# A change to a kernel

A Trainium2 kernel in raw Bass. Each change is traced through the code before it is run; then its result is given, and at the end why.

## The inputs

From the reference program:

~~~python
D_MODEL = 1024
BATCH = 1
SEQ = 512
DEPTH = 2
CHUNK = 64
N_EVEN = (DEPTH + 1) // 2
N_ODD = DEPTH // 2
GLA_HEADS = 4
GLA_DK = 64
GLA_DV = 128
GLA_GATE_RANK = 16
GLA_TAU = 16.0
SWA_Q_HEADS = 8
SWA_KV_HEADS = 2
SWA_HEAD_DIM = 64
SWA_WINDOW = 128
SWA_WINDOW_CHUNKS = SWA_WINDOW // CHUNK
ROPE_THETA = 10000.0
GDN_HEADS = 8
GDN_DK = 128
GDN_DV = 128
CONV_K = 4
CONV_CH = 2 * GDN_HEADS * GDN_DK + GDN_HEADS * GDN_DV
D_FF = ((8 * D_MODEL + 3 * 256 - 1) // (3 * 256)) * 256
ALPHA = (2 * DEPTH) ** 0.25
BETA_INIT = (8 * DEPTH) ** -0.25
LN_EPS = 1e-5
RMS_EPS = 1e-6
EVEN_WIDTHS = (GLA_HEADS * GLA_DK, GLA_HEADS * GLA_DK, GLA_HEADS * GLA_DV, GLA_GATE_RANK,
               GLA_HEADS * GLA_DV, SWA_Q_HEADS * SWA_HEAD_DIM, SWA_KV_HEADS * SWA_HEAD_DIM,
               SWA_KV_HEADS * SWA_HEAD_DIM)
EVEN_IN = sum(EVEN_WIDTHS)
EVEN_MIX = GLA_HEADS * GLA_DV + SWA_Q_HEADS * SWA_HEAD_DIM
ODD_WIDTHS = (CONV_CH, GDN_HEADS, GDN_HEADS, GDN_HEADS * GDN_DV)
def setup_inputs(seed: int = 0) -> dict:
    key = jax.random.key(seed)
    ks = jax.random.split(key, 24)
    f32 = jnp.float32
    nrm = lambda kk, shape, scale: jax.random.normal(kk, shape, f32) * scale
    dt0 = jnp.exp(jax.random.uniform(ks[10], (N_ODD, GDN_HEADS), f32, math.log(1e-3), math.log(1e-1)))
    return {
        'x': nrm(ks[0], (BATCH, SEQ, D_MODEL), 1.0),
        'ev_w_in': nrm(ks[1], (N_EVEN, D_MODEL, EVEN_IN), D_MODEL ** -0.5),
        'ev_gla_w_a2': nrm(ks[2], (N_EVEN, GLA_GATE_RANK, GLA_HEADS * GLA_DK), GLA_GATE_RANK ** -0.5),
        'ev_gla_b_a': nrm(ks[3], (N_EVEN, GLA_HEADS * GLA_DK), 0.1),
        'ev_gla_norm_g': 1.0 + nrm(ks[4], (N_EVEN, GLA_HEADS * GLA_DV), 0.02),
        'ev_swa_sinks': nrm(ks[5], (N_EVEN, SWA_Q_HEADS), 1.0),
        'ev_w_out': nrm(ks[6], (N_EVEN, EVEN_MIX, D_MODEL), BETA_INIT * EVEN_MIX ** -0.5),
        'od_w_in': nrm(ks[7], (N_ODD, D_MODEL, ODD_IN), D_MODEL ** -0.5),
        'od_conv_w': nrm(ks[8], (N_ODD, CONV_K, CONV_CH), CONV_K ** -0.5),
        'od_a_log': jnp.log(jax.random.uniform(ks[9], (N_ODD, GDN_HEADS), f32, 1.0, 16.0)),
        'od_dt_bias': dt0 + jnp.log(-jnp.expm1(-dt0)),
        'od_norm_g': 1.0 + nrm(ks[11], (N_ODD, GDN_DV), 0.02),
        'od_w_out': nrm(ks[12], (N_ODD, ODD_MIX, D_MODEL), BETA_INIT * ODD_MIX ** -0.5),
        'ffn_w_gate': nrm(ks[13], (DEPTH, D_MODEL, D_FF), D_MODEL ** -0.5),
        'ffn_w_up': nrm(ks[14], (DEPTH, D_MODEL, D_FF), D_MODEL ** -0.5),
        'ffn_w_down': nrm(ks[15], (DEPTH, D_FF, D_MODEL), BETA_INIT * D_FF ** -0.5),
        'ln1_g': 1.0 + nrm(ks[16], (DEPTH, D_MODEL), 0.02),
        'ln1_b': nrm(ks[17], (DEPTH, D_MODEL), 0.02),
        'ln2_g': 1.0 + nrm(ks[18], (DEPTH, D_MODEL), 0.02),
        'ln2_b': nrm(ks[19], (DEPTH, D_MODEL), 0.02),
    }
def setup_inputs(seed=0):
    import zlib
    import numpy as np
    out = dict(_drawn_inputs(seed))
    spreads = {}
    factors = {'ev_gla_w_a2': 3.332,
     'ev_gla_b_a': 8.0,
     'ev_gla_norm_g': 8.0,
     'ev_swa_sinks': 8.0,
     'od_norm_g': 67.017}
    for name, (base, spread) in spreads.items():
        noise = np.random.default_rng([zlib.crc32(name.encode()), seed]).standard_normal(out[name].shape)
        drawn = base * np.exp(spread * noise) if base else spread * noise
        out[name] = jnp.asarray(drawn.astype(out[name].dtype))
    for name, factor in factors.items():
        out[name] = (out[name] * factor).astype(out[name].dtype)
    return out
~~~

## The kernel

This version passes the check below. Parts that the changes do not touch are left out, as marked.

~~~python
from contextlib import ExitStack
import numpy as np
import concourse.bass as bass
from concourse import mybir
F32 = mybir.dt.float32
F32R = mybir.dt.float32r
I32 = mybir.dt.int32
ALU = mybir.AluOpType
ACT = mybir.ActivationFunctionType
AX = mybir.AxisListType.X
P = 128
D = 1024
SEQ = 512
NT = SEQ // P
KD = D // P
CH = 64
# ... lines 17 to 23 left out
QH, KVH, HD = 8, 2, 64
RH = HD // 2
GDN_H = 8
# ... lines 27 to 41 left out
SB = 32
# ... lines 43 to 71 left out
def weight_plan(A):
    blocks = []
    def add(name, w, k0, nk, c0, width):
        view = w[k0 * P:(k0 + nk) * P, c0:c0 + width].rearrange("(k p) n -> p k n", p=P)
        blocks.append((name, k0, nk, width, view))
    def add_tm(name, w, kt, c0, width):
        k0 = 0
        while k0 < kt:
            nk = (kt - k0) % 4 or 4
# ... lines 81 to 88 left out
        for half in range(2):
# ... lines 90 to 96 left out
    for half in range(2):
        add_tm(("mix", 0, half), A["ev_w_out"][0], KD, half * 512, 512)
    ffn(0)
    for part, c0 in ((1, OK0), (0, OQ0), (2, OV0)):
        for n in range(0, KD, 2):
            add(("conv", part * KD + n), od, 0, KD, c0 + n * P, 256)
    for half in range(2):
        add_tm(("og", half), od, KD, OG0 + half * 512, 512)
    for half in range(2):
        add_tm(("mix", 1, half), A["od_w_out"][0], KD, half * 512, 512)
# ... lines 107 to 112 left out
CONV_ORDER = [part * KD + n for part in (1, 0, 2) for n in range(KD)]
FILLERS = {(0, -1): ("og", 0, 0), (0, 0): ("og", 0, 1), (0, 1): ("og", 0, 2), (0, 2): ("og", 0, 3),
           (1, 1): ("og", 1, 0), (1, 3): ("og", 1, 1), (2, 1): ("og", 1, 2), (2, 3): ("og", 1, 3),
           (3, 1): ("mix", 1, 0, 0), (3, 3): ("mix", 1, 0, 1)}
TAIL_FILLERS = {0: [("mix", 0, 0, 0), ("mix", 0, 0, 1)], 1: [("mix", 1, 0, 2)]}
FILLED = set(FILLERS.values()) | set(TAIL_FILLERS[0]) | set(TAIL_FILLERS[1])
OG_ORDER = [FILLERS[k] for k in sorted(FILLERS) if FILLERS[k][0] == "og"]
# ... lines 120 to 130 stand in the diff
    u += [("gq", 0), ("gq", 1), ("gk", 0), ("gk", 1), ("ga",)]
    for t in tiles:
        u += [("qT", t), ("kT", t)]
    u += [("a2", 0), ("a2", 1)] + [("gv", t) for t in tiles]
    for t in tiles:
        u += [("score", t, 0), ("score", t, 1), ("kd", t), ("gr", t), ("gattn", t), ("gstate", t, 0), ("gout", t),
              ("gstate", t, 1), ("probT", t, 0), ("probT", t, 1), ("sout", t)]
        if t:
# ... lines 139 to 150 stand in the diff
        if i == DECAY_AT:
            u.append(("decay",))
        if i == ROWS32_AT:
# ... lines 154 to 158 left out
    for t in tiles:
# ... lines 160 to 170 left out
        u += [("oT", 1, t - 1, 0), ("oT", 1, t - 1, 1)] if t else []
        u += [("ds", t, 64)]
        u += both("o", "u") if t else both("u", "o")
# ... lines 174 to 185 stand in the diff
        elif key == FILLERS[0, -1]:
            ring, turn = [0, 1, 2, 3, 6, 7, 4, 5], 0
        if key in held:
# ... lines 189 to 195 left out
def trunk_kernel(nc, A, out):
# ... lines 197 to 203 left out
    with ctx:
# ... lines 205 to 216 left out
        x_hi = sb("x_hi", [P, KD, SEQ], F32R)
        x_lo = sb("x_lo", [P, KD, SEQ], F32R)
        x_at = here[0]
        x_tm = sb("x_tm", [P, NT, D])
        x_fm = sb("x_fm", [P, KD, SEQ], at=x_at)
        eye = sb("eye", [P, P])
        small0 = here[0]
        lnc = sb("lnc", [P, 66])
# ... lines 225 to 292 left out
        f_ab = sb("f_ab", [P, 4, SEQ])
# ... lines 294 to 308 left out
        ba_fm = sb("ba_fm", [P, SEQ], at=here[0])
# ... lines 310 to 317 left out
        OO = sb("OO", [P, GDN_H, P])
# ... lines 319 to 328 left out
        t_dram = nc.dram_tensor("t_blocks", (P, SB, 2, SB), F32).ap()
# ... lines 330 to 347 left out
        def bank(key):
            return banks[slot[key][0]]
        def full(e, key):
            if e is nc.vector or e is nc.scalar:
                e.drain()
            e.wait_ge(bank_full[slot[key][0]], slot[key][1] + 1)
        def taken(e, key):
            e.wait_ge(bank_taken[slot[key][0]], slot[key][1] + 1)
        def take(ins, key):
            ins.then_inc(bank_taken[slot[key][0]], 1)
        def pieces(b):
            _, _, nk, width, _v = blocks[b]
            n = nk if b == 0 else 2
            return [slice(i * nk // n * width, (i + 1) * nk // n * width) for i in range(n)]
# ... lines 362 to 367 left out
                e.wait_ge(w_lo_ready, split_count(b, i))
        def low_weights_all(e, b):
# ... lines 370 to 375 stand in the diff
            last = b + 1 == NB or blocks[b + 1][0] != name
            if name[0] in ("og", "gr"):
                key = max((*name, t) for t in range(NT))
                block_end.append((bank_full[slot[key][0]], slot[key][1] + 1))
            elif not last:
                count += 1
                block_end.append((w_used, count))
            else:
                key = {"skv": ("skv", NT - 1), "sq": ("sq", NT - 1), "gv": ("gv", NT - 1), "gr": ("gr", NT - 1),
                       "gq": ("gq", 1), "gk": ("gk", 1)}.get(name[0])
                if name[0] in ("gate", "up"):
                    key = (name[0], name[1], name[2] + 1)
                elif name[0] == "conv":
                    key = ("conv", name[1] + 1)
                elif key is None:
# ... lines 391 to 412 left out
        tile_cols = [slice(t * P, (t + 1) * P) for t in range(NT)]
# ... lines 414 to 416 left out
        def _(sp):
            def load_block(b):
                name, k0, nk, width, view = blocks[b]
# ... lines 420 to 427 left out
            sp.dma_start(eye[:, :], A["c_eye"]).then_inc(s["eye_landed"], 16)
# ... lines 429 to 440 left out
            for dst, src in small:
                sp.dma_start(dst, src).then_inc(consts, 16)
# ... lines 443 to 462 left out
            sp.dma_start(x_tm[:, :, :], A["x"][0].rearrange("(t p) d -> p t d", p=P)).then_inc(s["x_landed"], 16)
# ... lines 464 to 489 left out
            def load_blocks(t):
# ... lines 491 to 494 left out
                for q in range(P // SB):
                    src = t_dram[q * SB + t * GDN_H:q * SB + (t + 1) * GDN_H, :, :, :].rearrange("h i a c -> i h a c")
                    sp.dma_start(blocks_in[q * SB:(q + 1) * SB, :, :, :], src).then_inc(s["blocks_landed"], 16)
# ... lines 498 to 502 left out
            load_until(first_block[("gate", 1, 0)] + 1)
# ... lines 504 to 509 left out
            for t in range(NT):
                for h in range(2):
                    c = slice(h * 512, (h + 1) * 512)
                    sp.wait_ge(y_half[t][h], 1)
                    sp.dma_start(out[0, t * P:(t + 1) * P, c], x_tm[:, t, c]).then_inc(s["out_sent"], 16)
            sp.wait_ge(s["out_sent"], 16 * 2 * NT)
        @block_.gpsimd
        def _(pool):
            def split_lo(b):
                for i, c in enumerate(pieces(b)):
# ... lines 520 to 530 stand in the diff
            pool.memset(q_pad[:, :, :], 0.0).then_inc(zeroed, 1)
            pool.memset(g_at[:, :, :], 0.0).then_inc(zeroed, 1)
            pool.memset(g_S[:, :, :, :], 0.0).then_inc(zeroed, 1)
# ... lines 534 to 536 left out
            affine, turned = {}, {}
            for i, name in ((1, ("gate", 0, 0)), (2, ("conv", KD)), (3, ("gate", 1, 0))):
                turned[first_block[name]] = i
                for t in range(NT):
                    affine[first_block[name] + 1 + t] = (i, t)
            def gate_times_norm(place, t):
                name = FILLERS.get((t, place))
                if name is not None and name[0] == "og":
# ... lines 545 to 563 left out
            def delta_rule():
                pool.wait_ge(consts, 16 * (N_CONST + N_CONST_ODD))
                pool.wait_ge(s["x_affine"], 4 * NT)
                for t in range(NT):
# ... lines 568 to 590 left out
                    for name in (("og", 1), ("mix", 1, 0)):
# ... lines 592 to 595 left out
            for b in range(2, NB):
                if first_block[("og", 1)] <= b < first_block[("mix", 1, 1)]:
                    continue
                split_lo(b)
                if b == first_block[("gr",)] + 1:
                    for t in range(NT):
# ... lines 602 to 613 stand in the diff
                    pool.wait_ge(s["x_affine"], n + 1)
                    pool.tensor_tensor(x_tm[:, t, :], x_tm[:, t, :], ln_rows[:, 1, :], ALU.add)\
                        .then_inc(s["x_affine"], 1)
# ... lines 617 to 619 left out
        def _(act):
            steps = [0]
            split = [0]
            def link(ins):
                steps[0] += 1
                ins.then_inc(s["act_step"], 1)
                act.wait_ge(s["act_step"], steps[0])
            def split_to(b):
                while split[0] <= min(b, NB - 1):
                    i = split[0]
                    act.wait_ge(w_landed[i % 2], 16 * (i // 2 + i % 2))
                    if i >= 2:
                        act.wait_ge(*block_end[i - 2])
                        low_weights_all(act, i - 2)
# ... lines 634 to 645 stand in the diff
            def round_o(layer, t):
                for i in range(2):
                    full(act, ("oT", layer, t, i))
                    act.activation(x_hi[:, 4 * i:4 * i + 4, tile_cols[t]], fm4(("oT", layer, t, i)),
                                   ACT.Copy).then_inc(s["o_hi_ready"], 1)
            def ffn(layer):
                for f in range(0, KF, 2):
                    b = first_block[("gate", layer, f)]
                    split_to(b + 1)
                    for j in range(2):
                        full(act, ("gate", layer, f + j))
                        if f:
                            taken(act, ("up", layer, f + j - 2))
                        take(act.activation(f_ab[:, j, :], bank(("gate", layer, f + j))[:, :], ACT.Silu),
                             ("gate", layer, f + j))
                    split_to(b + 2)
                    for j in range(2):
                        taken(act, ("up", layer, f + j))
                        act.activation(h_hi[:, f + j, :], f_ab[:, 2 + j, :], ACT.Copy).then_inc(s["h_hi_ready"], 1)
# ... lines 665 to 667 left out
            _, _, nk, width, view = blocks[0]
            for kk, c in enumerate(pieces(0)):
                act.dma_start(w_raw[:, 0, c], view[:, kk, :]).then_inc(w_first[kk], 16)
            act.wait_ge(s["warm_ready"], 1)
            act.activation(rstd[:, 0:1], warm[:, 0:1].bitcast(F32), ACT.Copy)
            def round_first(k):
                act.wait_ge(x_fm_landed[k], 16)
                act.activation(x_hi[:, k, :], x_fm[:, k, :], ACT.Copy).then_inc(s["x_hi_ready"], 1)
            for kk, c in enumerate(pieces(0)):
                act.wait_ge(w_first[kk], 16)
                act.activation(w_hi[:, 0, c], w_raw[:, 0, c], ACT.Copy).then_inc(s["w_first_hi"], 1)
# ... lines 679 to 711 left out
            act.activation(g_e[:, :, :], g_e[:, :, :], ACT.Ln, bias=1.0).then_inc(s["a2_exp"], 1)
            act.wait_ge(s["g_scan"], 2)
            act.activation(g_e[:, :, :], g_B[:, :, :], ACT.Exp, scale=1.0 / TAU).then_inc(s["g_exp"], 1)
            act.wait_ge(s["g_gate"], 1)
            act.activation(s_p[:, :, :], s_p[:, :, :], ACT.Exp, scale=1.0 / TAU).then_inc(s["g_exp"], 1)
            act.wait_ge(s["k_decayed"], 1)
            act.activation(s_p[:, :, :], g_B[:, :, :], ACT.Exp, scale=-1.0 / TAU).then_inc(s["g_exp"], 1)
# ... lines 719 to 723 left out
            for t in range(NT):
# ... lines 725 to 732 left out
                take(act.activation(g_r[:, t, :], bank(("gr", t))[:, :], ACT.Silu), ("gr", t))
                if t == NT - 1:
                    split_to(first_block[("mix", 0, 0)])
                for g in range(KVH):
                    full(act, ("probT", t, g))
                    take(act.activation(s_pT[:, g, :], bank(("probT", t, g))[:, :], ACT.Copy), ("probT", t, g))
                if t == NT - 1:
                    split_to(first_block[("mix", 0, 0)] + 1)
                act.wait_ge(s["o_var"], t + 1)
                act.activation(g_var[:, :], g_var[:, :], ACT.Sqrt, scale=1.0 / GDV, bias=eps[:, 0:1])\
                   .then_inc(s["o_rstd"], 1)
                if t:
                    round_o(0, t - 1)
            round_o(0, NT - 1)
# ... lines 747 to 764 stand in the diff
                act.activation(qkv[:, n, :], conv_acc(i), ACT.Silu).then_inc(s["conv_silu"], 1)
            for i, n in enumerate(CONV_ORDER):
                split_to(first_block[("conv", n - n % 2)] + 1)
                full(act, ("conv", n))
                act.activation(conv_acc(i), bank(("conv", n))[:, :], ACT.Copy,
                               scale=convw[:, 9 * KD + n:9 * KD + n + 1]).then_inc(s["conv_raw"], 1)
                if i:
                    silu_conv(i - 1)
                if i == 1:
                    low_part_there(act, 2, KD - 2)
                    low_part_there(act, 2, KD - 1)
# ... lines 776 to 801 left out
                if i == ROWS_FROM:
                    act.wait_ge(s["a_blk_in"], 16 * (P // SB))
                    for j in range(2):
                        taken(act, last_before_blocks[j])
                        act.activation(a_blk[j], a_in[:, 16 * j:16 * j + 16, :], ACT.Copy).then_inc(s["a_blk_ready"], 1)
# ... lines 807 to 814 left out
            act.activation(rq[:, :, :], ssq[:, 1, :, :], ACT.Sqrt, bias=eps[:, 1:2]).then_inc(s["rn_ready"], 1)
# ... lines 816 to 825 left out
            for t in range(NT):
# ... lines 827 to 849 left out
                take(act.activation(SS[0:HALF, :, HALF:P], by_head(("ds", t, 64), 0, HALF, HALF), ACT.Copy), ("ds", t, 64))
# ... lines 851 to 853 left out
                for hg in range(2):
                    full(act, ("u", t, hg))
                    take(act.activation(EE[:, hsl[hg], :], fm4(("u", t, hg)), ACT.Copy), ("u", t, hg))
# ... lines 857 to 863 left out
                    act.activation(M1[:, hsl[hg], :], OO[:, hsl[hg], :], ACT.Square).then_inc(s["o_sq"], 1)
            output_rstd(NT - 1)
            round_o(1, NT - 1)
# ... lines 867 to 875 stand in the diff
        @block_.vector
        def _(dve):
            steps = [0]
            def link(ins):
                steps[0] += 1
                ins.then_inc(s["dve_step"], 1)
                dve.wait_ge(s["dve_step"], steps[0])
            def k4(key):
                return bank(key)[:, :].rearrange("p (k n) -> p k n", k=4)
            def across(col, n):
# ... lines 886 to 906 stand in the diff
                    cols = x_hi[:, 4 * i:4 * i + 4, tile_cols[t]].bitcast(F32)
                    take(dve.tensor_tensor(x_lo[:, 4 * i:4 * i + 4, tile_cols[t]], k4(("oT", layer, t, i)), cols,
                                           ALU.subtract), ("oT", layer, t, i))
            def layer_norm(i, group, layer):
                def normalise(t):
                    dve.wait_ge(s["ln_stat"], NT * (i - 1) + t + 1)
                    link(dve.reciprocal(rstd[:, t:t + 1], rstd[:, t:t + 1]))
                    if i == 4:
                        dve.wait_ge(s["ln_landed"], 32 * 4)
                        for h in range(2):
                            c = slice(h * 512, (h + 1) * 512)
                            dve.scalar_tensor_tensor(x_tm[:, t, c], x_tm[:, t, c], mv[:, t, 0:1], ln_rows[:, 0, c],
                                                     ALU.subtract, ALU.mult).then_inc(y_ready[t], 1)
                        for h in range(2):
                            c = slice(h * 512, (h + 1) * 512)
                            dve.wait_ge(y_ready[t], h + 1)
                            dve.scalar_tensor_tensor(x_tm[:, t, c], x_tm[:, t, c], rstd[:, t:t + 1], ln_rows[:, 1, c],
                                                     ALU.mult, ALU.add).then_inc(y_half[t][h], 1)
                        return
                    dve.tensor_scalar(x_tm[:, t, :], x_tm[:, t, :], mv[:, t, 0:1], rstd[:, t:t + 1],
                                      ALU.subtract, ALU.mult).then_inc(s["z_norm"], 1)
                for half in range(2):
                    for t in range(NT):
                        if (group, layer, half, t) not in FILLED:
                            add_sublayer(i, group, layer, half, t)
                        if half:
# ... lines 933 to 944 stand in the diff
                    dve.wait_ge(s["x_affine"], 2 * NT * (i - 2) + 2 * (t + 1))
                else:
                    dve.wait_ge(s["x_landed"], 16)
                full(dve, key)
                cols = x_tm[:, t, half * 512:(half + 1) * 512]
                take(dve.scalar_tensor_tensor(cols, cols, ALPHA, bank(key)[:, :], ALU.mult, ALU.add), key)
                taken(dve, key)
                dve.bn_stats(stats[:, t, half, :], cols).then_inc(s["half_stats"], 1)
            def ffn(layer):
                for f in range(KF):
                    n = layer * KF + f
                    taken(dve, ("gate", layer, f))
                    full(dve, ("up", layer, f))
                    take(dve.tensor_tensor(f_ab[:, 2 + f % 2, :], bank(("up", layer, f))[:, :], f_ab[:, f % 2, :],
                                           ALU.mult), ("up", layer, f))
                    dve.wait_ge(s["h_hi_ready"], n + 1)
                    dve.tensor_tensor(h_lo[:, f, :], f_ab[:, 2 + f % 2, :], h_hi[:, f, :].bitcast(F32), ALU.subtract)\
# ... lines 962 to 964 left out
            for k in range(KD):
# ... lines 966 to 970 left out
                dve.wait_ge(s["x_hi_ready"], k + 1)
                dve.tensor_tensor(x_lo[:, k, :], x_fm[:, k, :], x_hi[:, k, :].bitcast(F32), ALU.subtract)\
                   .then_inc(s[("x_lo_even", "x_lo_odd")[k % 2]], 1)
# ... lines 974 to 991 left out
            for t in range(NT):
                dve.wait_ge(s["sv_copied"], t + 1)
                even = k_pad[:, t, :, :].rearrange("p (g e) c -> p g e c", e=2)
                src = bank(("skv", t))[:, 0:KVH * HD].rearrange("p (h d) -> p h d", h=KVH)
# ... lines 996 to 1034 left out
            for t in range(NT):
# ... lines 1036 to 1051 left out
                for c in range(2):
# ... lines 1053 to 1055 left out
                    for h in range(GH):
                        rows = slice((h % 2) * GDK, (h % 2 + 1) * GDK)
                        col = (2 * t + c + 1) * CH - 1
# ... lines 1059 to 1079 left out
                dve.tensor_reduce(g_var[:, :], heads4(sq), AX, ALU.add).then_inc(s["o_var"], 1)
# ... lines 1081 to 1088 left out
                take(dve.tensor_tensor(o_tm[:, t % 2, 512:D].rearrange("p (h n) -> p h n", h=QH),
                                       bank(key)[:, :].rearrange("p (h n) -> p h n", h=QH),
                                       across(s_den[:, :], HD), ALU.mult), key)
                if t:
                    round_o(0, t - 1)
            for key in TAIL_FILLERS[0]:
# ... lines 1095 to 1104 stand in the diff
                flat = col.rearrange("p t h -> p (t h)")
                return flat.unsqueeze(2).broadcast_to([P, flat.shape[1], SB])
            def bank16(key):
                return bank(key)[:, :].rearrange("p (m c) -> p m c", c=SB)
            def square_sums(name, which):
                for j in range(2):
# ... lines 1111 to 1113 left out
                    link(dve.tensor_reduce(ssq[:, which, 2 * j:2 * j + 2, :].rearrange("p t h -> p (t h)"), tmp, AX, ALU.add))
            def solve_row(r):
# ... lines 1116 to 1120 left out
                link(dve.tensor_reduce(t_blkT[:, 0:r, r], prod, AX, ALU.add))
# ... lines 1122 to 1132 left out
            for i, n in enumerate(CONV_ORDER):
# ... lines 1134 to 1146 left out
                    take(dve.tensor_copy(ba_fm[:, :], bank(("ba_fm",))[:, :]), ("ba_fm",))
# ... lines 1148 to 1162 left out
                if i == DECAY_AT:
                    full(dve, ("decay",))
                    dve.tensor_copy(dec_rows[:, :], bank(("decay",))[0:TH, 4 * TH:4 * TH + P]).then_inc(s["dec_rows_ready"], 1)
# ... lines 1166 to 1176 left out
                if i == ROWS32_AT:
                    for j in range(2):
                        full(dve, ("dr32", j))
                        part = decay32[:, 16 * j:16 * j + 16, :]
# ... lines 1181 to 1183 left out
                if i == GRAM_FROM + KD - 1:
# ... lines 1185 to 1194 left out
                    for j in range(2):
                        taken(dve, ("gr32", j))
                        part = a32[:, 16 * j:16 * j + 16, :]
# ... lines 1198 to 1222 left out
            def out_square_sum(t):
                for hg in range(2):
                    dve.wait_ge(s["o_sq"], 2 * t + hg + 1)
                    dve.tensor_reduce(oms[:, hsl[hg]], M1[:, hsl[hg], :], AX, ALU.add).then_inc(s["ov_ready"], 1)
# ... lines 1227 to 1231 left out
            for t in range(NT):
# ... lines 1233 to 1304 left out
                for hg in H if t < NT - 1 else ():
                    key = ("kv", t, hg)
                    full(dve, key)
                    if t == 0:
                        take(dve.tensor_copy(ST[:, hsl[hg], :], k4(key)), key)
                        continue
                    for h in range(4 * hg, 4 * hg + 4):
                        ins = dve.scalar_tensor_tensor(ST[:, h, :], ST[:, h, :], edl[:, h:h + 1],
                                                       k4(key)[:, h % 4, :], ALU.mult, ALU.add)
                    take(ins, key)
            out_square_sum(NT - 1)
            for hg in range(2):
                out_scale(NT - 1, hg)
            for key in TAIL_FILLERS[1]:
# ... lines 1319 to 1325 stand in the diff
        def _(pe):
            def fill(key):
                b, nth = slot[key]
                if nth:
                    pe.wait_ge(bank_taken[b], nth)
                return bank(key)
            def done(ins, key):
                ins.then_inc(bank_full[slot[key][0]], 1)
            def mm3(out_ap, st, mv_, start, stop):
                pe.matmul(out_ap, st[0], mv_[0], start=start, stop=False)
                pe.matmul(out_ap, st[0], mv_[1], start=False, stop=False)
                return pe.matmul(out_ap, st[1], mv_[0], start=False, stop=stop)
            def weights_there(b, kk):
                nk, n = blocks[b][2], len(pieces(b))
                if kk % (nk // n) == 0:
                    low_weights(pe, b, kk // (nk // n))
            def weights(b, kk, c0, width):
                n = blocks[b][3]
                at_ = kk * n + c0
                return tuple(w[:, b % 2, at_:at_ + width] for w in (w_hi, w_lo))
            def xcols(k, cols):
                return x_hi[:, k, cols], x_lo[:, k, cols]
            def hcols(k, cols):
# ... lines 1349 to 1362 stand in the diff
                        done(ins, keys[n])
            def few_columns(key, w):
                ps = fill(key)
                quarters = P // SB
                for j, x in enumerate((x_hi, x_lo)):
                    for k in range(KD):
                        q = k % quarters
                        ins = pe.matmul(ps[q * SB:(q + 1) * SB, :], w[:, k, :], x[:, k, :].bitcast(F32),
# ... lines 1371 to 1377 stand in the diff
                    if pair_last and k0 + nk + blocks[b + 1][2] == kt:
                        break
                    steps = [(kk, t) for kk in range(nk) for t in tiles]
                    if in_turn and k0 + nk == kt:
# ... lines 1382 to 1387 stand in the diff
                            waited = kk
                        key = (*name, t)
                        ps = fill(key) if k0 + kk == 0 else bank(key)
                        ins = mm3(ps[:, 0:width], src(k0 + kk, tile_cols[t]), weights(b, kk, 0, width),
                                  k0 + kk == 0, k0 + kk == kt - 1)
                        if k0 + kk == kt - 1:
                            done(ins, key)
                    if k0 + nk < kt:
                        ins.then_inc(w_used, 1)
                    b += 1
                if not pair_last:
                    return
                for t in tiles:
                    for bb in (b, b + 1):
                        _, k0, nk, width, _v = blocks[bb]
                        for kk in range(nk):
                            if t == tiles[0]:
                                weights_there(bb, kk)
                                wait_k(k0 + kk)
                            ins = mm3(bank((*name, t))[:, 0:width], src(k0 + kk, tile_cols[t]),
                                      weights(bb, kk, 0, width), k0 + kk == 0, k0 + kk == kt - 1)
                    done(ins, (*name, t))
            def no_wait(k):
                pass
            def tile_of(key, k0=0, k1=KD):
                b = first_block[key[:-1]]
                if key[0] == "mix" and k0 == 0:
                    for i in range(2):
                        taken(pe, ("oT", key[1], key[-1], i))
                ps = fill(key) if k0 == 0 else bank(key)
                for k in range(k0, k1):
                    weights_there(b + k // 4, k % 4)
                    ins = mm3(ps[:, :], xcols(k, tile_cols[key[-1]]), weights(b + k // 4, k % 4, 0, 512),
                              k == 0, k == KD - 1)
                if k1 == KD:
                    done(ins, key)
# ... lines 1424 to 1437 stand in the diff
                        pe.wait_ge(s["o_even"], t + 1)
                        taken(pe, ("sout", t))
                    else:
                        pe.wait_ge(s["o_odd"], 2 * t + i + 1)
                    ps = fill(("oT", layer, t, i))
                    for j in range(4):
                        k = 4 * i + j
                        src = o_tm[:, t % 2, k * P:(k + 1) * P] if layer == 0 else OO[:, k, :]
                        ins = pe.transpose(ps[:, j * P:(j + 1) * P], src, eye[:, :])
                    done(ins, ("oT", layer, t, i))
            def mix_and_norm(layer):
                def have(k):
# ... lines 1450 to 1457 stand in the diff
                    b = first_block[("gate", layer, f)]
                    fm_block(b, [("gate", layer, f), ("gate", layer, f + 1)], fresh)
                    fm_block(b + 1, [("up", layer, f), ("up", layer, f + 1)])
                def have(k):
# ... lines 1462 to 1468 stand in the diff
            tm_group(("sq",), lambda k: low_part_there(pe, 0, k))
            tm_group(("skv",), no_wait)
            pe.wait_ge(s["eye_landed"], 16)
            pe.wait_ge(consts, 16 * N_CONST)
            for i, (src, n) in enumerate(((vec_rows, 66), (conv_rows, 96))):
                ps = fill(("const", i))
                done(pe.transpose(ps[:, 0:n], src[0:n, :], eye[0:n, 0:n]), ("const", i))
# ... lines 1476 to 1478 left out
            for t in range(NT):
                ps = fill(("qT", t))
                taken(pe, ("sq", t))
                for j in range(4):
                    ins = pe.transpose(ps[:, j * P:(j + 1) * P], q_rot[:, t, j * P:(j + 1) * P], eye[:, :])
                done(ins, ("qT", t))
                ps = fill(("kT", t))
# ... lines 1486 to 1493 left out
            tm_group(("gv",), no_wait)
# ... lines 1495 to 1501 left out
            def across_chunks(t, c, ps, start):
                rows = slice(c * CH, (c + 1) * CH)
                cols = slice(t * P + c * CH, t * P + (c + 1) * CH)
# ... lines 1505 to 1515 left out
            for t in range(NT):
# ... lines 1517 to 1551 left out
                for g in range(KVH):
                    pe.wait_ge(s["s_prob"], KVH * t + g + 1)
                    ps = fill(("probT", t, g))
                    for j in range(4):
                        ins = pe.transpose(ps[:, j * P:(j + 1) * P], s_p[:, g, j * P:(j + 1) * P], eye[:, :])
                    done(ins, ("probT", t, g))
                ps = fill(("sout", t))
# ... lines 1559 to 1567 left out
                done(ins, ("sout", t))
                if t:
                    turn_o(0, t - 1)
            for key in TAIL_FILLERS[0]:
                tile_of(key)
# ... lines 1573 to 1579 stand in the diff
                    ps = fill((name, t // 2)) if h == 0 and t % 2 == 0 else bank((name, t // 2))
                    col = (t % 2 * GDN_H + h) * SB
                    for q in range(P // SB):
                        own = qkv[:, n0 + h, t * P + q * SB:t * P + (q + 1) * SB]
                        ins = pe.matmul(ps[q * SB:(q + 1) * SB, col:col + SB], own, own, start=True, stop=True)
                    if t % 2 and h == KD - 1:
                        done(ins, (name, t // 2))
            fm_block(first_block[("conv", KD)], [("conv", KD), ("conv", KD + 1)], fresh=2)
            for i, n in enumerate(CONV_ORDER):
                b = first_block[("conv", n - n % 2)]
                if i >= 2:
                    ps = fill(("conv", n))
                    for k in range(KD):
                        if n % 2 == 0:
                            weights_there(b, k)
                        ins = mm3(ps[:, :], weights(b, k, (n % 2) * P, P), xcols(k, ALL), k == 0, k == KD - 1)
                    done(ins, ("conv", n))
# ... lines 1597 to 1634 left out
            for t in range(NT):
# ... lines 1636 to 1638 left out
                if t == 0:
                    pe.wait_ge(s["conv_silu"], len(CONV_ORDER))
# ... lines 1641 to 1765 left out
~~~

## The check

Each version is built for the chip and then run in the instruction-level simulator with its race detector on. The run must end, and the outputs must be finite and agree with the reference within bounds. A version can fail by a data race, a semaphore race, a deadlock, NaN or inf, wrong values, a read of memory that it has not written, or a refusal by the build. The simulator fills memory that was never written with NaN and refuses most reads of bytes that still belong to an earlier tile.

## Change 1, to the kernel above

~~~diff
--- before.py
+++ after.py
@@ -120,11 +120,14 @@
 def unit_plan():
     u = []
     tiles = range(NT)
-    def ln(i):
-        u.extend(("xT", i, k) for k in range(KD))
+    def turned(i, half):
+        u.extend(("xT", i, half, j) for j in range(KD // 2))
     def ffn(layer):
         for f in range(0, KF, 2):
-            u.extend([("gate", layer, f), ("gate", layer, f + 1), ("up", layer, f), ("up", layer, f + 1)])
+            u.extend([("gate", layer, f), ("gate", layer, f + 1)])
+            if f == 0:
+                turned(2 * layer + 1, 1)
+            u.extend([("up", layer, f), ("up", layer, f + 1)])
         for half in range(2):
             u.extend(("down", layer, half, t) for t in tiles)
     u += [("sq", t) for t in tiles] + [("skv", t) for t in tiles] + [("const", 0), ("const", 1)]
@@ -139,12 +142,13 @@
             u += [("oT", 0, t - 1, 0), ("oT", 0, t - 1, 1)]
     u += TAIL_FILLERS[0] + [("oT", 0, NT - 1, 0), ("oT", 0, NT - 1, 1)]
     u += [("mix", 0, half, t) for half in range(2) for t in tiles if ("mix", 0, half, t) not in FILLED]
-    ln(1)
+    turned(1, 0)
     ffn(0)
-    ln(2)
+    turned(2, 0)
     for i, n in enumerate(CONV_ORDER):
         u.append(("conv", n))
         if i == 1:
+            turned(2, 1)
             u.append(("ba_fm",))
         if i == 2:
             u.append(("ba",))
@@ -174,12 +178,12 @@
         u += both("kv") if t < NT - 1 else []
     u += TAIL_FILLERS[1] + [("oT", 1, NT - 1, 0), ("oT", 1, NT - 1, 1)]
     u += [("mix", 1, half, t) for half in range(2) for t in tiles if ("mix", 1, half, t) not in FILLED]
-    ln(3)
+    turned(3, 0)
     ffn(1)
     held = {(name, j): 6 + j for name in ("gr32", "qg32") for j in range(2)}
     uses, slots, turn, ring = [0] * 8, {}, 0, list(range(8))
     for key in u:
-        if key == ("conv", CONV_ORDER[0]):
+        if key == ("ba_fm",):
             ring, turn = list(range(6)), 0
         elif key == ("conv", CONV_ORDER[BLOCKS_AT]):
             ring, turn = list(range(4)), 0
@@ -370,6 +374,12 @@
             low_weights(e, b, len(pieces(b)) - 1)
         def low_part_there(e, i, k):
             e.wait_ge(s[("x_lo_even", "x_lo_odd")[k % 2]], KD // 2 * i + k // 2 + 1)
+        token_halves = [slice(0, SEQ // 2), slice(SEQ // 2, SEQ)]
+        def half_part_there(e, i, half, k):
+            j = k // 2
+            e.wait_ge(s[("x_lo_even", "x_lo_odd")[j % 2]], KD // 2 * i + 2 * half + j // 2 + 1)
+        def high_parts_there(e, i, half, j):
+            e.wait_ge(s["x_hi_ready"], KD * i + KD // 2 * half + j + 1)
         block_end = []
         count = 0
         for b, (name, k0, nk, width, _) in enumerate(blocks):
@@ -520,11 +530,13 @@
                     pool.wait_ge(w_hi_ready, split_count(b, i))
                     pool.tensor_tensor(w_lo[:, b % 2, c], w_raw[:, b % 2, c], w_hi[:, b % 2, c].bitcast(F32),
                                        ALU.subtract).then_inc(w_lo_ready, 1)
-            def low_parts(i):
-                for k in range(1, KD, 2):
-                    pool.wait_ge(s["x_hi_ready"], KD * i + k + 1)
-                    pool.tensor_tensor(x_lo[:, k, :], f_ab[:, k % 4, :], x_hi[:, k, :].bitcast(F32), ALU.subtract)\
-                        .then_inc(s["x_lo_odd"], 1)
+            def low_parts(i, half):
+                cols = token_halves[half]
+                for j in range(1, KD // 2, 2):
+                    taken(pool, ("xT", i, half, j))
+                    high_parts_there(pool, i, half, j)
+                    pool.tensor_tensor(x_lo[:, 2 * j:2 * j + 2, cols], f_ab[:, j, :].rearrange("p (k n) -> p k n", k=2),
+                                       x_hi[:, 2 * j:2 * j + 2, cols].bitcast(F32), ALU.subtract).then_inc(s["x_lo_odd"], 1)
             split_lo(1)
             pool.memset(s_vsh[:, :, :], 0.0).then_inc(zeroed, 1)
             pool.memset(s_kT[:, :, 0:CH], 0.0).then_inc(zeroed, 1)
@@ -602,12 +614,13 @@
                         taken(pool, ("gr", t))
                         pool.tensor_tensor(g_r[:, t, :], g_r[:, t, :], g_norm[:, :], ALU.mult)\
                             .then_inc(s["gr_ready"], 1)
-                if b in turned:
-                    low_parts(turned[b])
+                for half in range(2):
+                    if b - half in turned:
+                        low_parts(turned[b - half], half)
                 if b in affine:
                     i, t = affine[b]
                     n = 2 * (NT * (i - 1) + t)
-                    full(pool, ("xT", i, KD - 1))
+                    full(pool, ("xT", i, 1, KD // 2 - 1))
                     pool.wait_ge(s["ln_landed"], 32 * i)
                     pool.tensor_tensor(x_tm[:, t, :], x_tm[:, t, :], ln_rows[:, 0, :], ALU.mult)\
                         .then_inc(s["x_affine"], 1)
@@ -634,12 +647,13 @@
                     for c in pieces(i):
                         act.activation(w_hi[:, i % 2, c], w_raw[:, i % 2, c], ACT.Copy).then_inc(w_hi_ready, 1)
                     split[0] += 1
-            def round_x(i):
-                for k in range(KD):
-                    taken(act, ("xT", i, k))
-                    act.activation(x_hi[:, k, :], f_ab[:, k % 4, :], ACT.Copy).then_inc(s["x_hi_ready"], 1)
-            def layer_norm(i):
-                for t in range(NT):
+            def round_x(i, half):
+                for j in range(KD // 2):
+                    taken(act, ("xT", i, half, j))
+                    act.activation(x_hi[:, 2 * j:2 * j + 2, token_halves[half]], f_ab[:, j, :].rearrange("p (k n) -> p k n", k=2),
+                                   ACT.Copy).then_inc(s["x_hi_ready"], 1)
+            def layer_norm(i, tiles=range(NT)):
+                for t in tiles:
                     act.wait_ge(s["ln_var"], NT * (i - 1) + t + 1)
                     act.activation(rstd[:, t:t + 1], mv[:, t, 1:2], ACT.Sqrt, bias=eps[:, 0:1])\
                        .then_inc(s["ln_stat"], 1)
@@ -747,18 +761,22 @@
             split_to(first_block[("mix", 0, 1)])
             full(act, ("mix", 0, 0, NT - 1))
             split_to(first_block[("gate", 0, 0)])
-            layer_norm(1)
+            layer_norm(1, range(3))
+            round_x(1, 0)
+            layer_norm(1, (3,))
             split_to(first_block[("gate", 0, 0)] + 1)
-            round_x(1)
+            round_x(1, 1)
             ffn(0)
             split_to(first_block[("conv", KD)])
-            layer_norm(2)
+            layer_norm(2, range(3))
+            round_x(2, 0)
+            layer_norm(2, (3,))
             split_to(first_block[("conv", KD)] + 1)
             act.dma_start(ba_w[:, :, :], A["od_w_in"][0][:, BA0:BA0 + SB].rearrange("(k p) n -> p k n", p=P))\
                .then_inc(s["ba_landed"], 16)
             for dst, c0, n in ((o_upto, 0, P), (o_negt, P, P)):
                 act.dma_start(dst[:, :], A["c_odd"][:, c0:c0 + n]).then_inc(consts, 16)
-            round_x(2)
+            round_x(2, 1)
             def silu_conv(i):
                 n = CONV_ORDER[i]
                 taken(act, ("conv", n))
@@ -867,9 +885,11 @@
             split_to(first_block[("mix", 1, 1)])
             full(act, ("mix", 1, 0, NT - 1))
             split_to(first_block[("gate", 1, 0)])
-            layer_norm(3)
+            layer_norm(3, range(3))
+            round_x(3, 0)
+            layer_norm(3, (3,))
             split_to(first_block[("gate", 1, 0)] + 1)
-            round_x(3)
+            round_x(3, 1)
             ffn(1)
             split_to(NB - 1)
             layer_norm(4)
@@ -886,21 +906,25 @@
                 return col.unsqueeze(2).broadcast_to([col.shape[0], col.shape[1], n])
             def over_heads(mat, heads):
                 return mat.unsqueeze(1).broadcast_to([mat.shape[0], heads, mat.shape[1]])
-            def round_x(i):
+            def round_x(i, half):
                 gcol = 32 * ((i + 1) % 2) + 8 * ((i - 1) // 2)
-                def low(k):
-                    dve.wait_ge(s["x_hi_ready"], KD * i + k + 1)
-                    dve.tensor_tensor(x_lo[:, k, :], f_ab[:, k % 4, :], x_hi[:, k, :].bitcast(F32), ALU.subtract)\
-                       .then_inc(s[("x_lo_even", "x_lo_odd")[k % 2]], 1)
-                for k in range(KD):
-                    full(dve, ("xT", i, k))
-                    if k >= 4:
-                        low_part_there(dve, i, k - 4)
-                    src = bank(("xT", i, k))[:, :]
-                    take(dve.tensor_scalar(f_ab[:, k % 4, :], src, lnc[:, gcol + k:gcol + k + 1],
-                                           lnc[:, gcol + 16 + k:gcol + 17 + k], ALU.mult, ALU.add), ("xT", i, k))
-                    if k % 2:
-                        low(k - 1)
+                cols = token_halves[half]
+                for j in range(KD // 2):
+                    key = ("xT", i, half, j)
+                    full(dve, key)
+                    if half:
+                        half_part_there(dve, i, 0, 2 * j)
+                    for k in (2 * j, 2 * j + 1):
+                        part = slice(k % 2 * 256, (k % 2 + 1) * 256)
+                        ins = dve.tensor_scalar(f_ab[:, j, part], bank(key)[:, part], lnc[:, gcol + k:gcol + k + 1],
+                                                lnc[:, gcol + 16 + k:gcol + 17 + k], ALU.mult, ALU.add)
+                    take(ins, key)
+                    if j % 2 == 0:
+                        taken(dve, key)
+                        high_parts_there(dve, i, half, j)
+                        dve.tensor_tensor(x_lo[:, 2 * j:2 * j + 2, cols], f_ab[:, j, :].rearrange("p (k n) -> p k n", k=2),
+                                          x_hi[:, 2 * j:2 * j + 2, cols].bitcast(F32), ALU.subtract)\
+                           .then_inc(s["x_lo_even"], 1)
             def round_o(layer, t):
                 for i in range(2):
                     dve.wait_ge(s["o_hi_ready"], 2 * (NT * layer + t) + i + 1)
@@ -933,12 +957,13 @@
                             dve.wait_ge(s["half_stats"], 2 * NT * (i - 1) + NT + t + 1)
                             dve.bn_aggr(mv[:, t, :], stats[:, t, :, :].rearrange("p a b -> p (a b)"))\
                                .then_inc(s["ln_var"], 1)
-                            if i == 4:
-                                normalise(t)
-                            elif t:
-                                normalise(t - 1)
-                if i < 4:
-                    normalise(NT - 1)
+                            if i < 4 and t == 0:
+                                continue
+                            if i < 4 and t == 1:
+                                normalise(0)
+                            normalise(t)
+                            if i < 4 and t >= 2:
+                                round_x(i, t - 2)
             def add_sublayer(i, group, layer, half, t):
                 key = (group, layer, half, t)
                 if i > 1:
@@ -1095,10 +1120,8 @@
                 add_sublayer(1, *key)
             round_o(0, NT - 1)
             layer_norm(1, "mix", 0)
-            round_x(1)
             ffn(0)
             layer_norm(2, "down", 0)
-            round_x(2)
             low_part_there(dve, 2, KD - 2)
             low_part_there(dve, 2, KD - 1)
             def over_tokens(col):
@@ -1319,7 +1342,6 @@
                 add_sublayer(3, *key)
             round_o(1, NT - 1)
             layer_norm(3, "mix", 1)
-            round_x(3)
             ffn(1)
             layer_norm(4, "down", 1)
         @block_.tensor
@@ -1349,14 +1371,24 @@
                 return h_hi[:, k, cols], h_lo[:, k, cols]
             ALL = slice(0, SEQ)
             def fm_block(b, keys, fresh=None, width=P):
-                steps = [(n, k) for n in range(len(keys)) for k in range(KD)]
+                for half in range(2) if fresh is not None else ():
+                    if half:
+                        turn_x(fresh, 1)
+                    cols = token_halves[half]
+                    for k in range(KD):
+                        if half == 0:
+                            weights_there(b, k)
+                        half_part_there(pe, fresh, half, k)
+                        for n in range(len(keys)):
+                            ps = fill(keys[n]) if half == 0 and k == 0 else bank(keys[n])
+                            ins = mm3(ps[:, cols], weights(b, k, n * P, P), xcols(k, cols), k == 0, k == KD - 1)
+                            if half and k == KD - 1:
+                                done(ins, keys[n])
                 if fresh is not None:
-                    steps = [(n, k) for k in range(KD) for n in range(len(keys))]
-                for n, k in steps:
+                    return
+                for n, k in [(n, k) for n in range(len(keys)) for k in range(KD)]:
                     if n == 0:
                         weights_there(b, k)
-                    if fresh is not None and n == 0:
-                        low_part_there(pe, fresh, k)
                     ps = fill(keys[n]) if k == 0 else bank(keys[n])
                     ins = mm3(ps[:, :], weights(b, k, n * P, P), xcols(k, ALL), k == 0, k == KD - 1)
                     if k == KD - 1:
@@ -1371,7 +1403,7 @@
                                         start=j == 0 and k < quarters, stop=j == 1 and k >= KD - quarters,
                                         skip_group_check=True)
                 done(ins, key)
-            def tm_group(name, wait_k, src=xcols, kt=KD, in_turn=False, tiles=range(NT), pair_last=False):
+            def tm_group(name, wait_k, src=xcols, kt=KD, in_turn=False, tiles=range(NT), pair_last=False, early=None):
                 b = first_block[name]
                 while b < NB and blocks[b][0] == name:
                     _, k0, nk, width, _v = blocks[b]
@@ -1382,6 +1414,8 @@
                         steps = [(kk, t) for t in tiles for kk in range(nk)]
                     waited = -1
                     for kk, t in steps:
+                        if early is not None and k0 + nk == kt and (kk, t) == (1, tiles[-1]):
+                            early()
                         if kk > waited:
                             weights_there(b, kk)
                             wait_k(k0 + kk)
@@ -1424,14 +1458,16 @@
             def filler(t, place, k0=0, k1=KD):
                 if (t, place) in FILLERS:
                     tile_of(FILLERS[t, place], k0, k1)
-            def turn_x(i):
-                for t in range(NT):
+            def turn_x(i, half):
+                for t in (2 * half, 2 * half + 1):
                     pe.wait_ge(s["z_norm"], NT * (i - 1) + t + 1)
                     for k in range(KD):
-                        ps = fill(("xT", i, k)) if t == 0 else bank(("xT", i, k))
-                        ins = pe.transpose(ps[:, tile_cols[t]], x_tm[:, t, k * P:(k + 1) * P], eye[:, :])
-                        if t == NT - 1:
-                            done(ins, ("xT", i, k))
+                        key = ("xT", i, half, k // 2)
+                        ps = fill(key) if t % 2 == 0 and k % 2 == 0 else bank(key)
+                        col = k % 2 * 256 + t % 2 * P
+                        ins = pe.transpose(ps[:, col:col + P], x_tm[:, t, k * P:(k + 1) * P], eye[:, :])
+                        if t % 2 and k % 2:
+                            done(ins, key)
             def turn_o(layer, t):
                 for i in range(2):
                     if layer == 0:
@@ -1450,8 +1486,8 @@
                     taken(pe, ("oT", layer, NT - 1, k // 4))
                 for half in range(2):
                     tiles = [t for t in range(NT) if ("mix", layer, half, t) not in FILLED]
-                    tm_group(("mix", layer, half), have, in_turn=half == 1, tiles=tiles)
-                turn_x(2 * layer + 1)
+                    tm_group(("mix", layer, half), have, in_turn=half == 1, tiles=tiles,
+                             early=(lambda: turn_x(2 * layer + 1, 0)) if half else None)
             def ffn(layer):
                 for f in range(0, KF, 2):
                     fresh = 2 * layer + 1 if f == 0 else None
@@ -1462,7 +1498,8 @@
                     pe.wait_ge(s["h_lo_ready"], layer * KF + k + 1)
                 for half in range(2):
                     tm_group(("down", layer, half), have, hcols, KF, in_turn=half == 1,
-                             pair_last=(layer, half) == (1, 1))
+                             pair_last=(layer, half) == (1, 1),
+                             early=(lambda: turn_x(2, 0)) if (layer, half) == (0, 1) else None)
             pe.wait_ge(s["warm_ready"], 1)
             for _ in range(16):
                 pe.matmul(bank(("skv", NT - 1))[:, :], warm[:, 0:P], warm[:, :], start=True, stop=True)
@@ -1573,7 +1610,6 @@
             turn_o(0, NT - 1)
             mix_and_norm(0)
             ffn(0)
-            turn_x(2)
             def own_products(name, n0, i0, h):
                 pe.wait_ge(s["conv_silu"], i0 + h + 1)
                 for t in range(NT):
~~~

### Trace

1. The hunks in order.
   - `unit_plan`: eight `("xT", i, k)` units become `("xT", i, half, j)`. Half 1 follows the first gate or conv pair. The six-bank ring starts at `("ba_fm",)`.
   - Helpers: `token_halves`, `half_part_there`, `high_parts_there`, on `x_lo_even`, `x_lo_odd`, `x_hi_ready`.
   - Pool: `low_parts(i, half)` runs at block b and b+1. `affine` waits for `("xT", i, 1, 3)`.
   - ACT: `round_x` by half, `layer_norm` for tiles 0 to 2, then tile 3.
   - DVE: `round_x` by half inside `layer_norm`; `normalise` moves earlier.
   - PE: `fm_block` with `fresh` runs two column halves with `turn_x(fresh, 1)` between them. `tm_group` gets `early`. `turn_x` fills four banks per half.

2. Layout. PE writes `col = k % 2 * 256 + t % 2 * P`: k=0,t=0 at 0; k=0,t=1 at 128; k=1,t=1 at 384; k=7,t=3 at 384 of bank j=3. DVE takes `part` 0:256 for even k, 256:512 for odd k. The view `(k n)` with k=2 gives [P,2,256], equal to `x_hi[:, 2j:2j+2, cols]`. Pool touches only SBUF here. Every index agrees.

3. Do the semaphore counts keep their base? `x_hi_ready` gains 4+4 per i; `high_parts_there` for i=1, half=1, j=3 asks 8+4+4=16, the total after i=1. `x_lo_even` gains j=0,2 per half, so four per i; `half_part_there(2, 1, k=7)` has j=3, odd, and asks 8+2+1+1=12. The old `low_part_there(.., 2, KD-2)` asks even 8+3+1=12, also the full total. From i=1 on, odd comes from Pool only and even from DVE only. The thresholds identify the intended completions.

4. Does `early` form a cycle? It fires in the last block at t=3, kk=1. The mix blocks have four k each; down has KF = 2816/128 = 22, blocks 2,4,4,4,4,4, so the last also has four. `turn_x(i, 0)` waits `z_norm` 4(i-1)+1 and +2. DVE produces these at half=1, t=1, needing only tiles 0 and 1, whose `done` came earlier. At t=2 DVE normalises tile 2 and enters `round_x(i, 0)`; tile 2 was done before `early`. PE then finishes tile 3. ACT issues stats 0 to 2, rounds half 0, then does stat 3, the same order as DVE. DVE does tile 3, `normalise(3)`, `round_x(i, 1)`, while PE does gate half 0 and reaches `turn_x(fresh, 1)`. Nothing there needs gate output. No cycle.

5. Do Pool and the weights cycle? At the gate block g, Pool does `split_lo(g)`, then `low_parts(i,0)`. At g+1 it waits for ACT's high split, which ACT does after stat 3; that split waits `block_end[g-1]`, the end of the last mix or down block, which PE reaches without the new half. `low_parts(i,1)` follows and `affine` comes after it in the same iteration. For i=3, g lies after the `("mix", 1, 1)` blocks, outside the skipped range. It closes.

6. Does rounding half 0 overwrite x_hi/x_lo still read? PE may be multiplying tile 3 (columns 384:512) when ACT writes 0:256. Those columns were last read by tiles 0 and 1, issued before the transposes; the Trainium skill's TensorE page states that matmuls start and complete in program order, and `done` on the transpose leads to `take` and `taken`. Half 1 is written only after `turn_x(.,1)`, after the whole group. Down reads h, not x. Disjoint or ordered.

7. f_ab reuse. Half 1 writes `f_ab[:, j]` after `half_part_there(dve, i, 0, 2 * j)`; that low part itself followed ACT's high read, so both readers are covered. The following silu overwrites f_ab after `full` of gate, and PE posted that only after waiting for all half 1 low parts. Same-engine reads on DVE follow `taken(dve, key)`, attached to the second `tensor_scalar`. The definitions of tensors that might share f_ab's bytes are left out, so earlier timing against them cannot be checked.

8. Accumulation bits. The skill's PSUM page says a first matmul clears the bits of the whole bank but not data. Half 0 of both keys is complete through k=7 before half 1 starts in those banks, so the clear loses no running sum. Half 1's own groups use two separate banks. `done` comes only at half 1, k=7. Values survive.

9. Banks. Counting units: 10, 15, 23, 29, 29+44+6=79, 83, 89 before `xT(1,0)`. Thus xT(1,0) takes banks 1,2,3,4; gates 5,6; xT(1,1) 7,0,1,2. Bank 0 held mix(0,1,3), which DVE takes at t=3 before `normalise(3)`, so the wait is met. ffn(0) ends at 149: xT(2,0) is on 5,6,7,0, conv on 1,2, xT(2,1) on 3,4,5,6. Bank 5 held xT(2,0,0), taken. `ba_fm` goes to bank 0, last xT(2,0,3), taken. PE's fill order (conv pair, xT half 1, then ba_fm) matches the plan.

10. Could the new ring start hang? conv 2 gets bank 1 (after conv 0), `ba` gets bank 2 (after conv 1). ACT and DVE handle conv 0 and 1 in loop order without waiting for later PE work as printed; the lines placing DVE's take of conv 1 against `ba` are left out. No printed line makes conv 1's take depend on `ba`. Held banks 6 and 7 last carry xT(2,1,3) and xT(2,0,2), both taken.

11. For i=3 the eight preceding units are mix(1,0,2), two oT, mix(1,0,3), mix(1,1,0..3); xT(3,0) reuses the first four, all taken before `normalise(0)`. For i=4, `continue` is skipped and every tile is normalised once.

12. ACT's `ba_w` load stays after `split_to(first_block[("conv", KD)] + 1)`, which still waits for the last down block. `x_tm` is changed by Pool only after the last transpose, through `full(pool, ("xT", i, 1, KD // 2 - 1))`.

13. Forecast: no fault follows from the printed lines. The riskiest new access is ACT's write of x_hi columns 0:256 while tile 3 is being multiplied, closed by `taken(act, ("xT", i, half, j))` behind in-order transposes. The residual risk is in the omitted aliases and the shifted conv banks. A pass is expected.

Verdict before the run: it passes the check (chance of passing: 84 in 100).

### Result

The version passed the check.

## Why change 1 passed

A near version failed with a data race:

~~~text
PsumBankConflict: PSUM bank conflict (core 0): DVE READ(bank1) and the earlier Activation READ(bank1) both use PSUM bank 1, partitions 0-31, and nothing orders them: the earlier instruction is Activation instruction #120 and engine DVE is only synchronized with Activation instructions through #118.
Prior Instruction I-1338 : ACT Activation out=[dt.float32r@x_hi_52_set+512:[[4096, 128], [1, 256]]] in=[dt.float32@bank1_set+256:[[512, 128], [1, 256]], dt.float32@lnc_57_set+17:[[66, 128], [1, 1]], dt.float32@lnc_57_set+1:[[66, 128], [1, 1]], 0] func=ActivationFunctionType.Identity  update:S[x_hi_ready]++1
[cut]
~~~

From that version to this one:

~~~diff
--- before.py
+++ after.py
@@ -380,5 +380,5 @@
             e.wait_ge(s[("x_lo_even", "x_lo_odd")[j % 2]], KD // 2 * i + 2 * half + j // 2 + 1)
         def high_parts_there(e, i, half, j):
-            e.wait_ge(s["x_hi_ready"], KD + 2 * KD * (i - 1) + KD * half + 2 * j + 2)
+            e.wait_ge(s["x_hi_ready"], KD * i + KD // 2 * half + j + 1)
         block_end = []
         count = 0
@@ -649,11 +649,8 @@
                     split[0] += 1
             def round_x(i, half):
-                gcol = 32 * ((i + 1) % 2) + 8 * ((i - 1) // 2)
-                for k in range(KD):
-                    if k % 2 == 0:
-                        full(act, ("xT", i, half, k // 2))
-                    z = bank(("xT", i, half, k // 2))[:, k % 2 * 256:(k % 2 + 1) * 256]
-                    act.activation(x_hi[:, k, token_halves[half]], z, ACT.Identity, scale=lnc[:, gcol + k:gcol + k + 1],
-                                   bias=lnc[:, gcol + 16 + k:gcol + 17 + k]).then_inc(s["x_hi_ready"], 1)
+                for j in range(KD // 2):
+                    taken(act, ("xT", i, half, j))
+                    act.activation(x_hi[:, 2 * j:2 * j + 2, token_halves[half]], f_ab[:, j, :].rearrange("p (k n) -> p k n", k=2),
+                                   ACT.Copy).then_inc(s["x_hi_ready"], 1)
             def layer_norm(i, tiles=range(NT)):
                 for t in tiles:
~~~

The easiest place to break is the PSUM bank of each `("xT", i, half, j)`. Both ACT and DVE need its contents, one for `x_hi` and one for `f_ab`.

In the near version ACT waited only with `full(act, ("xT", i, half, k // 2))` and then read the bank. DVE's `full(dve, key)` opens the same bank to `dve.tensor_scalar(f_ab[:, j, part], bank(key)[:, part], ...)`. Nothing ordered the two reads. The message shows this: ACT writes `x_hi` at offset 512, columns 0:256 of k=1, reading bank 1 from 256. Bank 1 is ("xT", 1, 0, 0), because 89 units precede it. The DVE instruction is not printed; it is likely that `tensor_scalar`.

In this version ACT waits with `taken(act, ("xT", i, half, j))`, which DVE posts on its second `tensor_scalar`, and then reads `f_ab[:, j, :]` in SBUF. DVE is the only reader of the bank, and PE refills it only after `taken`. `high_parts_there` counts one increment per j, matching four per half.

The rule is in the message and in the skill's PSUM page: two engines on one bank and quadrant collide, reads against reads included.

The trace in hindsight. The deciding line is in step 13, `taken(act, ("xT", i, half, j))`, but the trace credits it with protecting `x_hi` columns from PE. It never asks whether ACT and DVE could read one PSUM bank together, which is what the near run shows. Step 2 places DVE's read of the bank and step 7 follows `f_ab`, without drawing that conclusion. Step 9's count of 89 units and its bank 1 for xT(1,0) agree with the message. Steps 7 and 10 left doubts on omitted aliases and on conv 1's take against `ba`; the pass settles both for the simulator. A chip run is not run.

To carry over. When a change reworks how two engines consume one PSUM bank, check that both do not read it with nothing but the same `full` before them; reads against reads in one bank and quadrant need an order too.
